# A change to a kernel

A Trainium2 kernel in Tile. Each change is traced through the code before it is run; then its result is given, and at the end why.

## The inputs

From the reference program:

~~~python
D_MODEL = 1024
BATCH = 1
SEQ = 1024
DEPTH = 1
DEC_BATCH = 8
DEC_SEQ = 16
PAST_LEN = 512
CHUNK = 64
EPS = 1e-6
A_CHUNK = 128
A_GROUPS = 8
A_WIDTH = D_MODEL
A_GDIM = A_WIDTH // A_GROUPS
B_HEADS = 4
B_DK = 256
B_DV = 512
B_QK = B_HEADS * B_DK
B_V = B_HEADS * B_DV
ROPE_BASE = 10000.0
SPLITS = (A_WIDTH, 2 * A_WIDTH, 2 * A_WIDTH + B_QK, 2 * A_WIDTH + 2 * B_QK,
          2 * A_WIDTH + 2 * B_QK + B_V, 2 * A_WIDTH + 2 * B_QK + 2 * B_V)
IN_COLS = 2 * A_WIDTH + 2 * B_QK + 2 * B_V + 2 * D_MODEL
P_HEADS = 8
P_NKEYS = 128
P_EXPERTS = P_NKEYS * P_NKEYS
P_DKEY = 256
P_HALF = P_DKEY // 2
P_TOPK = 16
P_BLOCK = 256
kernel_name = "hybrid_sgu_retention_peer_stream_step"
_drawn_inputs = setup_inputs
def setup_inputs(seed: int = 0) -> dict:
    key = jax.random.key(seed)
    ks = jax.random.split(key, 21)
    f = jnp.float32
    nrm = lambda k, shape, scale: jax.random.normal(k, shape, f) * scale
    return {
        "x_prompt": nrm(ks[0], (BATCH, SEQ, D_MODEL), 1.0),
        "x_sample": nrm(ks[1], (DEC_BATCH, DEC_SEQ, D_MODEL), 1.0),
        "state_ret": nrm(ks[2], (DEPTH, DEC_BATCH, B_HEADS, B_DK, B_DV), 0.1),
        "w_in": nrm(ks[3], (DEPTH, D_MODEL, IN_COLS), D_MODEL ** -0.5),
        "w_s": nrm(ks[4], (DEPTH, A_GROUPS, A_CHUNK, A_CHUNK), A_CHUNK ** -0.5),
        "b_s": 1.0 + nrm(ks[5], (DEPTH, A_GROUPS, A_CHUNK), 0.02),
        "g_sgu": 1.0 + nrm(ks[6], (DEPTH, A_WIDTH), 0.02),
        "w_proj_a": nrm(ks[7], (DEPTH, A_WIDTH, D_MODEL), A_WIDTH ** -0.5),
        "w_proj_b": nrm(ks[8], (DEPTH, B_V, D_MODEL), B_V ** -0.5),
        "b_gate": nrm(ks[9], (DEPTH, 2 * D_MODEL), 0.01),
        "w_out": nrm(ks[10], (DEPTH, D_MODEL, D_MODEL), D_MODEL ** -0.5),
        "g_mix": 1.0 + nrm(ks[11], (DEPTH, D_MODEL), 0.02),
        "g_ffn": 1.0 + nrm(ks[12], (DEPTH, D_MODEL), 0.02),
        "w_query": nrm(ks[13], (DEPTH, D_MODEL, P_HEADS * P_DKEY), D_MODEL ** -0.5),
        "sub_keys_1": nrm(ks[14], (DEPTH, P_NKEYS, P_HALF), P_HALF ** -0.5),
        "sub_keys_2": nrm(ks[15], (DEPTH, P_NKEYS, P_HALF), P_HALF ** -0.5),
        "expert_u": nrm(ks[16], (DEPTH, P_EXPERTS, D_MODEL), D_MODEL ** -0.5),
        "expert_v": nrm(ks[17], (DEPTH, P_EXPERTS, D_MODEL), D_MODEL ** -0.5),
        "g_final": 1.0 + nrm(ks[18], (D_MODEL,), 0.02),
    }
def setup_inputs(seed=0):
    import zlib
    import numpy as np
    out = dict(_drawn_inputs(seed))
    spreads = {}
    factors = {'b_s': 8.0,
     'g_sgu': 2.759,
     'b_gate': 8.0,
     'g_ffn': 8.0,
     'w_query': 4.169,
     'sub_keys_1': 4.204,
     'sub_keys_2': 4.248,
     'expert_u': 4.605,
     'expert_v': 4.128,
     'g_final': 2.899}
    for name, (base, spread) in spreads.items():
        noise = np.random.default_rng([zlib.crc32(name.encode()), seed]).standard_normal(out[name].shape)
        drawn = base * np.exp(spread * noise) if base else spread * noise
        out[name] = __import__('jax').numpy.asarray(drawn.astype(out[name].dtype))
    for name, factor in factors.items():
        out[name] = (out[name] * factor).astype(out[name].dtype)
    return out
~~~

## The kernel

This version passes the check below. Parts that the changes do not touch are left out, as marked.

~~~python
from contextlib import ExitStack
import concourse.bass as bass
import concourse.tile as tile
from concourse import mybir
from concourse._compat import with_exitstack
F32 = mybir.dt.float32
F32R = mybir.dt.float32r
BF16 = mybir.dt.bfloat16
I32 = mybir.dt.int32
U32 = mybir.dt.uint32
AF = mybir.ActivationFunctionType
OP = mybir.AluOpType
AX = mybir.AxisListType
P = 128
D = 1024
KD = D // P
NTILE = 9
HEADS, DK, DV = 4, 256, 512
PH, NKEYS, TOPK = 8, 128, 16
HK = PH * TOPK
NB, LS = 8, 16
PAST = 512
EPS = 1e-6
GAMMA = [1.0 - 2.0 ** (-5.0 - h) for h in range(HEADS)]
U_IN, U_PA, U_PB, U_OUT, U_Q, N_UNITS = 0, 80, 88, 104, 112, 128
C_GMIX, C_GSGU, C_BG, C_SK1, C_SK2 = 0, 8, 16, 32, 160
N_VEC = 288
K_KDP, K_EPP, K_DMP, K_TRI, K_IOTA, K_ID = 0, 4, 8, 520, 648, 776
N_CST = 904
S_KDS, S_EPS, S_DMS, S_TRS = 0, 32, 36, 548
N_SMP = 676
GROUPS = [[0], [1, 2, 3, 4], [5, 6, 7, 8]]
JOBS = [("g", 0), ("p", 1), ("g", 2), ("p", 3), ("g", 4), ("p", 7), ("p", 8), ("g", 5), ("g", 6)]
DENSE = [t for kind, t in JOBS if kind == "p"]
TD = len(DENSE) * P
LT = 16
BE = 4
@with_exitstack
def step_kernel(ctx: ExitStack, tc: tile.TileContext, x, state, wall, wst, bs, rows, vec, cst, smp, cosd, sind, euv,
                eud, evd,
                y_p, y_s, st_p, st_s, sgu_s):
    nc = tc.nc
    ctx.enter_context(tc.manual_schedule())
    const = ctx.enter_context(tc.tile_pool(name="const", bufs=1))
    dr = ctx.enter_context(tc.tile_pool(name="dr", bufs=1, space=bass.MemoryType.DRAM))
    peer = ctx.enter_context(tc.tile_pool(name="peer", bufs=1))
    wp = ctx.enter_context(tc.tile_pool(name="wp", bufs=2))
    trunk_sb, trunk_ps = ExitStack(), ExitStack()
    act = trunk_sb.enter_context(tc.tile_pool(name="act", bufs=1))
    gp = trunk_ps.enter_context(tc.tile_pool(name="gp", bufs=2, space=bass.MemoryType.PSUM))
    sp = trunk_ps.enter_context(tc.tile_pool(name="sp", bufs=4, space=bass.MemoryType.PSUM))
    mm, tr = nc.tensor.matmul, nc.tensor.transpose
    cs = const.tile([P, N_CST], F32, name="cs")
    nc.sync.dma_start(cs, cst)
    vc = const.tile([P, N_VEC], F32, name="vc")
    nc.sync.dma_start(vc, vec)
    ident = cs[:, K_ID:K_ID + P]
    sk = [vc[:, C_SK1:C_SK1 + P], vc[:, C_SK2:C_SK2 + P]]
    hb = const.tile([P, 16], F32, name="hb")
    nc.vector.tensor_scalar(hb, vc[:, C_BG:C_BG + 16], 0.5, None, op0=OP.mult)
    epst = const.tile([P, 1], F32, name="epst")
    nc.vector.memset(epst, EPS)
    gfin = const.tile([P, D], F32, name="gfin")
    nc.sync.dma_start(gfin, row_bcast(rows, 2))
    xsp, tsp, ssp = [], [], []
    for i in range(NTILE):
        xsp.append(dr.tile([P, D], F32, name=f"xsp{i}"))
        tsp.append(dr.tile([P, D], F32, name=f"tsp{i}"))
        ssp.append(dr.tile([P, PH, 2 * P], F32, name=f"ssp{i}"))
    pdr = dr.tile([TD // LT, P, NKEYS * LT], F32, name="pdr")
    iota = const.tile([P, TOPK], BF16, name="iota")
    nc.vector.tensor_copy(iota, cs[:, K_IOTA:K_IOTA + TOPK])
    stsp = [dr.tile([P, 2, DV], F32, name=f"stsp{h}") for h in range(HEADS)]
    order = []
    for g in range(len(GROUPS)):
        for h in range(HEADS):
            for b in (8 + h, 12 + h, 16 + 2 * h, 17 + 2 * h, 24 + 2 * h, 25 + 2 * h):
                order += [U_IN + 2 * b, U_IN + 2 * b + 1]
# ... lines 79 to 86 left out
        order += [U_OUT + i for i in range(8)] + [U_Q + i for i in range(16)]
    per = len(order) // len(GROUPS)
    whole = lambda n: len(GROUPS[n // per]) == 1
    NRAW, NPART, NBK = 2, 3, 3
    wst_ = {"take": 0, "load": 0, "split": 0}
    raws, parts = {}, {}
    def load(n):
        u, whole_tag = order[n], ("wraw", "whi", "wlo")[n % 3]
        t = wp.tile([P, 4, 256], F32, name="wraw", **({"tag": whole_tag} if whole(n) else {}),
                    bufs=NPART if whole(n) and n % 3 else NRAW)
        nc.sync.dma_start(t, wall[u])
        return t
    def take():
        n = wst_["take"]
        wst_["take"] += 1
        while wst_["split"] < min(n + 2, len(order)):
# ... lines 103 to 110 left out
            else:
                hi = wp.tile([P, 4, 256], F32R, name="whi", bufs=NPART)
                lo = wp.tile([P, 4, 256], F32R, name="wlo", bufs=NPART)
# ... lines 114 to 118 left out
    def products(w, a):
        return [(w[0], a[0])] if len(a) == 1 else [(w[0], a[0]), (w[1], a[0]), (w[0], a[1])]
    late = []
    def store(out, src, after=2):
        late.append([after, out, src])
    def flush(all_=False):
        for e in late:
            e[0] -= 1
        while late and (all_ or late[0][0] <= 0):
            _, out, src = late.pop(0)
            nc.sync.dma_start(out, src)
    def mm_us(n, parts=3):
        return n / 2400.0 * (4 if parts == 1 else 1)
    def gemm_f(acts, T, base, nk=2):
        ps = gp.tile([P, 2, 512], F32, name="gps")
# ... lines 134 to 144 left out
    def gemm_t(acts, nt, base):
        ps = gp.tile([P, 4, 256], F32, name="gps")
# ... lines 147 to 157 left out
        return ps[:, :nt]
    def split(parts, src, scale=None):
        if scale is None:
            nc.scalar.copy(parts[0], src)
        else:
            nc.scalar.activation(parts[0], src, AF.Copy, scale=scale)
        if len(parts) == 1:
            return
        if scale is None:
            nc.vector.tensor_tensor(parts[1], src, parts[0].bitcast(F32), op=OP.subtract)
        else:
            nc.vector.scalar_tensor_tensor(parts[1], src, scale, parts[0].bitcast(F32), op0=OP.mult, op1=OP.subtract)
    def sumsq(src, dst):
        junk = gp.tile([P, D], F32, name="gps")
        nc.scalar.activation(junk, src, AF.Square, accum_out=dst)
    def rstd_of(r, ssq, n, bias):
        nc.scalar.activation(r, ssq, AF.Sqrt, scale=1.0 / n, bias=bias)
        nc.vector.reciprocal(r, r)
    def pair_tiles(pool, T, tag, k=KD):
        return [pool.tile([P, k, T], F32R if T > P else F32, name=f"{tag}{j}", tag=f"{tag}{j}")
                for j in range(2 if T > P else 1)]
    def trunk(gi):
        tl = GROUPS[gi]
        nt = len(tl)
        T = nt * P
        sample = tl[0] == 0
        hT = pair_tiles(act, T, "h")
        with tc.tile_pool(name="p0", bufs=1) as pl:
            xt = pl.tile([P, nt, D], F32, name="xt")
            ss = pl.tile([P, 4], F32, name="ss")
# ... lines 188 to 193 left out
            for k in range(KD):
                ps = sp.tile([P, 512], F32, name="sps")
# ... lines 196 to 199 left out
        with tc.tile_pool(name="pm", bufs=1) as pm:
            pb = pm.tile([P, KD, T], F32, name="pb")
            with tc.tile_pool(name="p1", bufs=1) as pl:
                yield from retention(pl, tl, nt, T, sample, hT, pb)
            with tc.tile_pool(name="p2", bufs=1) as pl:
# ... lines 205 to 208 left out
        with tc.tile_pool(name="p3", bufs=1) as py:
            tT = pair_tiles(py, T, "y")
            with tc.tile_pool(name="p4", bufs=1) as pl:
                yield from project(pl, tl, nt, T, mT, tT)
                flush(True)
            with tc.tile_pool(name="p5", bufs=1) as pl:
                yield from query(pl, tl, nt, T, tT)
                flush(True)
    def retention(pl, tl, nt, T, sample, hT, pb):
        cosT = pl.tile([P, T], F32, name="cosT")
        sinT = pl.tile([P, T], F32, name="sinT")
        nc.sync.dma_start(cosT, cosd[:, tl[0] * P:tl[0] * P + T])
        nc.sync.dma_start(sinT, sind[:, tl[0] * P:tl[0] * P + T])
        cos2 = cosT[:, None, :].to_broadcast([P, 2, T])
        sin2 = sinT[:, None, :].to_broadcast([P, 2, T])
        if sample:
            cm = pl.tile([P, S_TRS], F32, name="cm")
            nc.sync.dma_start(cm, smp[:, :S_TRS])
            qm = pl.tile([P, 2, NB, 2 * LS], F32, name="qm")
            nc.vector.memset(qm, 0.0)
        def rotary(ps, name):
            a = pl.tile([P, 2, T], F32, name=name)
            b = pl.tile([P, 2, T], F32, name="rot", tag="sg")
            nc.vector.tensor_tensor(a, ps, cos2, op=OP.mult)
            nc.vector.tensor_tensor(b, ps, sin2, op=OP.mult)
            nc.vector.tensor_tensor(a[:, 0], a[:, 0], b[:, 1], op=OP.subtract)
            nc.vector.tensor_tensor(a[:, 1], a[:, 1], b[:, 0], op=OP.add)
            return a
        def finish(o):
            ybT = pair_tiles(pl, T, "y", 4)
            for i in range(nt):
                ps = sp.tile([P, 4, P], F32, name="sps")
                for k in range(4):
                    tr(ps[:, k], o[:, i, k * P:(k + 1) * P], ident)
                split([t[:, :, i * P:(i + 1) * P] for t in ybT], ps)
            return ybT
        def merge_b(ybT, h):
            for cb in range(4):
                dst = pb[:, 2 * cb:2 * cb + 2]
                if h == HEADS - 1:
                    th = pl.tile([P, 2, T], F32, name="th", tag="sg")
# ... lines 250 to 261 left out
        for h in range(HEADS):
# ... lines 263 to 267 left out
            v = pl.tile([P, nt, DV], F32, name="v")
# ... lines 269 to 271 left out
            sc = pl.tile([P, nt, P], F32, name="sc")
            kt = pl.tile([P, nt, 256], F32, name="kt")
            for i, t in enumerate(tl):
                cols = slice(i * P, (i + 1) * P)
                ps = sp.tile([P, 512], F32, name="sps")
# ... lines 277 to 282 left out
                if t == 0:
                    nc.scalar.copy(kt[:, i], ps[:, P:3 * P])
                    for c in range(2):
                        qv = q[:, c, cols].rearrange("p (b a l) -> p b a l", a=2, l=LS)
                        dv = qm[:, c].rearrange("p (b a) m -> p b a m", a=2)
                        for a in range(2):
                            nc.vector.tensor_copy(dv[:, :, a, a * LS:(a + 1) * LS], qv[:, :, a])
                else:
                    nc.scalar.activation(kt[:, i], ps[:, P:3 * P], AF.Copy, scale=cs[:, K_KDP + h:K_KDP + h + 1])
                yield 0.6
            ss = pl.tile([P, 4], F32, name="ss", bufs=2)
            S = None
            if tl[0] > 1:
                S = pl.tile([P, 2, DV], F32, name="S")
                nc.sync.dma_start(S, stsp[h])
            for i, t in enumerate(tl):
                cols = slice(i * P, (i + 1) * P)
                po = sp.tile([P, DV], F32, name="sps")
                if t == 0:
                    mm(po, sc[:, i], v[:, i], start=True, stop=False)
                    for b in range(NB):
                        c0 = S_KDS + h * NB + b
                        for c in range(2):
                            Sb = pl.tile([P, DV], F32, name="Sb", bufs=6)
                            nc.sync.dma_start(Sb, state[b, h, c * P:(c + 1) * P])
                            kb = pl.tile([P, P], F32, name="kb", bufs=2)
                            nc.scalar.activation(kb, kt[:, i, c * P:(c + 1) * P], AF.Copy, scale=cm[:, c0:c0 + 1])
                            pu = sp.tile([P, DV], F32, name="sps")
                            mm(pu, kb, v[:, i], start=True, stop=True)
                            r = 2 * LS * (b // 2)
                            mm(po[r:r + 2 * LS], qm[:, c, b], Sb, start=False, stop=b % 2 == 1 and c == 1)
                            nc.vector.scalar_tensor_tensor(Sb, Sb, GAMMA[h] ** LS, pu, op0=OP.mult, op1=OP.add)
                            store(st_s[b, h, c * P:(c + 1) * P], Sb, 1)
                        yield 3.5
                else:
                    mm(po, sc[:, i], v[:, i], start=True, stop=S is None)
                    pus = []
                    for c in range(2):
                        pu = sp.tile([P, DV], F32, name="sps")
                        mm(pu, kt[:, i, c * P:(c + 1) * P], v[:, i], start=True, stop=True)
                        pus.append(pu)
                    if S is not None:
                        for c in range(2):
                            mm(po, q[:, c, cols], S[:, c], start=False, stop=c == 1)
                        for c in range(2):
                            nc.vector.scalar_tensor_tensor(S[:, c], S[:, c], GAMMA[h] ** P, pus[c],
                                                           op0=OP.mult, op1=OP.add)
                    else:
                        S = pl.tile([P, 2, DV], F32, name="S")
# ... lines 332 to 340 left out
            rr = pl.tile([P, 4], F32, name="rr", bufs=2)
            ep, e = (cm, S_EPS + h) if sample else (cs, K_EPP + h)
            rstd_of(rr[:, :nt], ss[:, :nt], DV, ep[:, e:e + 1])
            for j in range(2):
                ps = yield from gemm_t(hT, nt, U_IN + 2 * (24 + 2 * h + j))
                sg = pl.tile([P, nt, 256], F32, name="sg", tag="sg")
# ... lines 347 to 354 left out
    def gating(pl, tl, nt, T, sample, hT, pb):
        va = pl.tile([P, nt, D], F32, name="va")
        wsb = {}
        if sample:
            trs = pl.tile([P, P], F32, name="trs")
            nc.sync.dma_start(trs, smp[:, S_TRS:S_TRS + P])
            w16 = pl.tile([P, 8, LS], F32, name="w16")
            for n in range(NB):
                nc.sync.dma_start(w16[n * LS:(n + 1) * LS], wst[:, :LS, :LS].rearrange("g m n -> m g n"))
        def prefetch_ws(g):
            if g < 8:
                bsb = pl.tile([P, P], F32, name="bsb", bufs=2)
                nc.sync.dma_start(bsb, row_bcast(bs, slice(g, g + 1)))
                ws = pl.tile([P, P], F32, name="ws", bufs=2)
                if sample:
                    r16 = lambda a: a.rearrange("p (b l) -> p b l", l=LS)
                    nc.vector.tensor_tensor(r16(ws), r16(trs), w16[:, g, None, :].to_broadcast([P, NB, LS]), op=OP.mult)
                else:
                    nc.sync.dma_start(ws, wst[g])
                    nc.vector.tensor_tensor(ws, ws, cs[:, K_TRI:K_TRI + P], op=OP.mult)
                wsb[g] = ws, bsb
# ... lines 376 to 380 left out
        ss = pl.tile([P, 4], F32, name="ss")
# ... lines 382 to 385 left out
        if sample:
            for j in range(2):
                cols = slice(j * 512, (j + 1) * 512)
                grow = pl.tile([P, 512], F32, name="grow", bufs=2)
# ... lines 390 to 393 left out
        for b in range(4):
            ups = yield from gemm_f(hT, T, U_IN + 2 * b)
            for c in range(2):
                g = 2 * b + c
                uT = pl.tile([P, T], F32, name="uT", bufs=2)
# ... lines 399 to 401 left out
                ps = sp.tile([P, 512], F32, name="sps")
                for i, t in enumerate(tl):
                    mm(ps[:, i * P:(i + 1) * P], va[:, i, g * P:(g + 1) * P], ws, start=True, stop=True)
                yt = pl.tile([P, T], F32, name="yt")
# ... lines 406 to 413 left out
        for cb in range(4):
            ps = yield from gemm_f(hT, T, U_IN + 2 * (32 + cb))
            th = []
            for c in range(2):
                j = 2 * cb + c
                th.append(pl.tile([P, T], F32, name="th", tag="uT", bufs=2))
# ... lines 420 to 425 left out
    def project(pl, tl, nt, T, mT, tT):
        grow = pl.tile([P, D], F32, name="grow")
        nc.sync.dma_start(grow, row_bcast(rows, 1))
        x1 = pl.tile([P, nt, D], F32, name="x1")
# ... lines 430 to 435 left out
        ss = pl.tile([P, 4], F32, name="ss")
        for i, t in enumerate(tl):
            sumsq(x1[:, i], ss[:, i:i + 1])
            rstd_of(ss[:, i:i + 1], ss[:, i:i + 1], D, epst)
            tt = pl.tile([P, D], F32, name="tt", bufs=2)
            nc.vector.scalar_tensor_tensor(tt, x1[:, i], ss[:, i:i + 1], grow, op0=OP.mult, op1=OP.mult)
            store(xsp[t], x1[:, i])
            store(tsp[t], tt, 1)
            for j in range(2):
                ps = sp.tile([P, 4, P], F32, name="sps")
# ... lines 446 to 449 left out
    def query(pl, tl, nt, T, tT):
        def scores(h, qh):
            for i, t in enumerate(tl):
                ps = sp.tile([P, 2, P], F32, name="sps")
                for c in range(2):
                    mm(ps[:, c], qh[:, c, i * P:(i + 1) * P], sk[c], start=True, stop=True)
                st = pl.tile([P, 2, P], F32, name="st", bufs=2 * nt)
                nc.scalar.copy(st, ps)
                store(ssp[t][:, h], st.rearrange("p a b -> p (a b)"), 1)
        prev = None
        for h in range(PH):
            qh = pl.tile([P, 2, T], F32, name="qh", bufs=2)
            nc.scalar.copy(qh, (yield from gemm_f(tT, T, U_Q + 2 * h)))
            if prev:
                scores(*prev)
# ... lines 465 to 468 left out
    GB, AHEAD, LAG = 4, 2, 1
    PACE = [4.2]
    ready = set()
    T_ = {}
    def topk_units(kind, t):
        d = T_[t] = {}
        if kind == "g":
            d["x"] = peer.tile([P, D], F32, name="tx", bufs=2)
            nc.sync.dma_start(d["x"], tsp[t])
            d["acc"] = peer.tile([P, D], F32, name="acc", bufs=2)
            nc.sync.dma_start(d["acc"], xsp[t])
            d["idx"] = peer.tile([P, HK], I32, name="idx", bufs=2)
            d["s"] = peer.tile([P, HK], F32, name="sdot", bufs=2)
        d["w"] = peer.tile([P, HK], F32, name="w", bufs=2)
        v12 = peer.tile([P, 2, PH, TOPK], F32, name="v12")
        i12 = peer.tile([P, 2, PH, TOPK], BF16, name="i12")
        tmp = peer.tile([P, P], F32, name="ktmp")
        sc = {}
        def load_s(h):
            if h < PH:
                sc[h] = peer.tile([P, 2 * P], F32, name="s12", bufs=2)
                nc.sync.dma_start(sc[h], ssp[t][:, h])
        def top16(src, tmp, v, ix):
            nc.vector.max(v[:, :8], src)
            nc.vector.max_index(ix[:, :8], v[:, :8], src)
            nc.vector.match_replace(tmp, v[:, :8], src, -3.0e38)
            nc.vector.max(v[:, 8:], tmp)
            nc.vector.max_index(ix[:, 8:], v[:, 8:], tmp)
        load_s(0)
        load_s(1)
        for h in range(PH):
            iu = peer.tile([P, 2, TOPK], U32, name="iu")
            for c in range(2):
                top16(sc[h][:, c * P:(c + 1) * P], tmp, v12[:, c, h], iu[:, c])
            nc.vector.tensor_copy(i12[:, :, h], iu)
            load_s(h + 2)
            yield 2.5
        cand = peer.tile([P, PH, 64], F32, name="cand", tag="oh")
        lo = 0
        for i0, i1, nj in ((0, 1, 16), (1, 4, 8), (4, 8, 4), (8, 16, 1)):
            ni = i1 - i0
            nc.vector.tensor_tensor(cand[:, :, lo:lo + ni * nj].rearrange("p h (i j) -> p h i j", j=nj),
                                    v12[:, 0, :, i0:i1, None].to_broadcast([P, PH, ni, nj]),
                                    v12[:, 1, :, None, :nj].to_broadcast([P, PH, ni, nj]), op=OP.add)
            lo += ni * nj
        vals = peer.tile([P, PH, TOPK], F32, name="vals")
        pos = peer.tile([P, PH, TOPK], U32, name="pos")
        for h in range(PH):
            top16(cand[:, h], tmp[:, :64], vals[:, h], pos[:, h])
# ... lines 518 to 521 left out
        pf, fi = (peer.tile([P, HK], F32, name=n) for n in ("pf", "fi"))
        sh = peer.tile([P, HK], U32, name="sh")
        ij = peer.tile([P, 2, HK], BF16, name="ij")
        ts, stt, tt = nc.vector.tensor_scalar, nc.vector.scalar_tensor_tensor, nc.vector.tensor_tensor
        nc.vector.tensor_copy(pf, pos)
        ts(sh, pos, 3, None, op0=OP.logical_shift_right)
        ts(fi, sh, -1.0, 0.0, op0=OP.add, op1=OP.max)
        ts(sh, pos, 2, None, op0=OP.logical_shift_right)
        stt(fi, sh, -6.0, fi, op0=OP.add, op1=OP.max)
        stt(fi, pf, -48.0, fi, op0=OP.add, op1=OP.max)
        nc.vector.tensor_copy(ij[:, 0], fi)
        tt(pf, pf, fi, op=OP.subtract)
        m = peer.tile([P, HK], F32, name="m", tag="sh")
        for lim, mul, out in ((8.0, 3.0, pf), (4.0, 4.0, pf), (1.0, 8.0, ij[:, 1])):
            ts(m, fi, lim, mul, op0=OP.min, op1=OP.mult)
            tt(out, pf, m, op=OP.subtract)
        yield 2.0
        e = d["e"] = peer.tile([P, 2, HK], F32, name="e12")
        for c in range(2):
            for q in range(2):
                n, hh = HK // 2, PH // 2
                hs = slice(q * n, (q + 1) * n)
                oh = peer.tile([P, n, TOPK], BF16, name="oh")
# ... lines 545 to 550 left out
        if kind == "g":
            stt(m, e[:, 0], float(NKEYS), e[:, 1], op0=OP.mult, op1=OP.add)
            nc.vector.tensor_copy(d["idx"], m)
        w3 = d["w"].rearrange("p (h k) -> p h k", k=TOPK)
        sm = peer.tile([P, PH], F32, name="sm")
        tt(w3, vals, vals[:, :, 0:1].to_broadcast([P, PH, TOPK]), op=OP.subtract)
        nc.scalar.activation(d["w"], d["w"], AF.Exp)
        nc.vector.tensor_reduce(sm, w3, axis=AX.X, op=OP.add)
        nc.vector.reciprocal(sm, sm)
        tt(w3, w3, sm[:, :, None].to_broadcast([P, PH, TOPK]), op=OP.mult)
        yield 1.0
    queue = []
    def dots(t, j, b):
        d = T_[t]
        nc.vector.tensor_tensor_reduce(out=b[:, :D], in0=b[:, :D], in1=d["x"], op0=OP.mult, op1=OP.add,
                                       scale=1.0, scalar=0.0, accum_out=d["s"][:, j:j + 1])
        nc.scalar.activation(d["s"][:, j:j + 1], d["s"][:, j:j + 1], AF.Gelu_apprx_tanh)
        nc.scalar.activation(d["s"][:, j:j + 1], d["s"][:, j:j + 1], AF.Copy, scale=d["w"][:, j:j + 1])
    def gathered(n_left):
        if len(queue) > AHEAD and queue[AHEAD] is not None:
            dots(*queue[AHEAD])
        if len(queue) > AHEAD + LAG:
            last = queue.pop()
            if last is not None:
                t, j, b = last
                d = T_[t]
                nc.vector.scalar_tensor_tensor(d["acc"], b[:, D:], d["s"][:, j:j + 1], d["acc"], op0=OP.mult, op1=OP.add)
                if j == HK - 1:
                    out_norm(d["acc"], d["x"], t)
                    del T_[t]
    def gather(t):
        d = T_[t]
        for j in range(HK):
            b = peer.tile([P, 2 * D], F32, name="gat", bufs=GB)
            nc.gpsimd.indirect_dma_start(out=b, out_offset=None, in_=euv,
                                         in_offset=bass.IndirectOffsetOnAxis(ap=d["idx"][:, j:j + 1], axis=0))
            queue.insert(0, (t, j, b))
            gathered(1)
            yield PACE[0]
    def drain():
        for _ in range(AHEAD + LAG + 1):
            queue.insert(0, None)
            gathered(0)
        queue.clear()
    def expand(t):
        d = T_.pop(t)
        ps = sp.tile([P, 3, P], F32, name="sps")
        tr(ps[:, 0], d["e"][:, 0], ident)
        tr(ps[:, 1], d["e"][:, 1], ident)
        tr(ps[:, 2], d["w"], ident)
        eT = peer.tile([P, 3, P], F32, name="eT")
        nc.scalar.copy(eT, ps)
        io = cs[:, K_IOTA:K_IOTA + P]
        st = None
        def products(c, ab):
            nonlocal st
            if c % 2 == 0:
                st = peer.tile([P, NKEYS, LT], F32, name="gat", bufs=GB)
            for q in range(2):
                ps = sp.tile([P, 4, P], F32, name="sps")
                for j in range(4):
                    mm(ps[:, j], ab[:, 0, 4 * q + j], ab[:, 1, 4 * q + j], start=True, stop=True)
                k = 8 * (c % 2) + 4 * q
                nc.scalar.copy(st[:, :, k:k + 4].rearrange("p e t -> p t e"), ps)
            if c % 2:
                nc.gpsimd.dma_start(pdr[DENSE.index(t) * (P // LT) + c // 2], st.rearrange("p e t -> p (e t)"))
        last = None
        for c in range(2 * P // LT):
            ab = peer.tile([P, 2, 8, P], F32, name="gat", bufs=GB)
            nc.vector.tensor_tensor(ab[:, 1], eT[:, 1, 8 * c:8 * c + 8, None].to_broadcast([P, 8, P]),
                                    io[:, None, :].to_broadcast([P, 8, P]), op=OP.is_equal)
            for j in range(8):
                k = 8 * c + j
                nc.vector.tensor_scalar(ab[:, 0, j], io, eT[:, 0, k:k + 1], eT[:, 2, k:k + 1],
                                        op0=OP.is_equal, op1=OP.mult)
            if last:
                products(*last)
            last = c, ab
            yield 4.0
        products(*last)
    def out_norm(acc, junk, t):
        r = peer.tile([P, 1], F32, name="rfin")
        nc.scalar.activation(junk, acc, AF.Square, accum_out=r)
        rstd_of(r, r, D, epst)
        nc.vector.scalar_tensor_tensor(acc, acc, r, gfin, op0=OP.mult, op1=OP.mult)
        nc.sync.dma_start(y_s if t == 0 else y_p[t - 1], acc)
    expanded = set()
    def jobs():
        pre = None
        for n, (kind, t) in enumerate(JOBS):
            if pre is None:
                while t not in ready:
                    yield None
                pre = topk_units(kind, t)
            for c in pre:
                yield c
            pre = None
            i = 0
            nxt = JOBS[n + 1] if n + 1 < len(JOBS) else (None, None)
            for c in (gather if kind == "g" else expand)(t):
                yield c
                i += 1
                if nxt[1] in ready and i % (4 if kind == "g" else 1) == 0:
                    if pre is None:
                        pre = topk_units(*nxt)
                    next(pre, None)
            if kind == "p":
                expanded.add(t)
            elif nxt[0] != "g":
                drain()
    side = jobs()
    tm = ts = 0.0
    def run_side(limit):
        nonlocal ts
        while ts < limit:
            try:
                c = next(side)
            except StopIteration:
                return
            if c is None:
                ts = limit
                return
            ts += c
    def advance(c):
        nonlocal tm
        tm += c
        flush()
        run_side(tm)
    for gi in range(len(GROUPS)):
        for c in trunk(gi):
            advance(c)
        ready.update(GROUPS[gi])
    trunk_sb.close()
    dq = ctx.enter_context(tc.tile_pool(name="dq", bufs=1))
    dense_sb = ExitStack()
    dt = dense_sb.enter_context(tc.tile_pool(name="dt", bufs=1))
    prep = ExitStack()
    dx = prep.enter_context(tc.tile_pool(name="dx", bufs=2))
    tT = [dt.tile([P, KD, TD], F32R, name=f"tT{j}") for j in range(2)]
    for n, t in enumerate(DENSE):
        xt = dx.tile([P, D], F32, name="dx")
        nc.sync.dma_start(xt, tsp[t])
        for j in range(2):
            ps = sp.tile([P, 4, P], F32, name="sps")
            for k in range(4):
                tr(ps[:, k], xt[:, (4 * j + k) * P:(4 * j + k + 1) * P], ident)
            split([w[:, 4 * j:4 * j + 4, n * P:(n + 1) * P] for w in tT], ps)
    while len(expanded) < len(DENSE):
        c = next(side)
# ... lines 700 to 703 left out
    dp = dense_sb.enter_context(tc.tile_pool(name="dp", bufs=1))
    dps = ctx.enter_context(tc.tile_pool(name="dps", bufs=1, space=bass.MemoryType.PSUM))
    outs = [(n, j) for j in range(2) for n in range(len(DENSE))]
    held, blocked = outs[:6], outs[6:]
    res = {o: dps.tile([P, 512], F32, name=f"res{o[0]}{o[1]}") for o in held}
    oacc = {o: dq.tile([P, 512], F32, name=f"oacc{o[0]}{o[1]}") for o in blocked}
    eu, ev, G, raw = {}, {}, {}, {}
    pt = None
    def fetch(e):
        if e < NKEYS:
            for name, src in (("eu", eud), ("ev", evd)):
                raw[name, e] = wp.tile([P, D], F32, name="wraw", bufs=NRAW)
                nc.sync.dma_start(raw[name, e], src[e].rearrange("p k e -> p (k e)") if name == "eu" else src[e])
    def split_u(e):
        if e < NKEYS:
            eu[e] = [wp.tile([P, D], F32R, name=n, bufs=NPART) for n in ("whi", "wlo")]
            split(eu[e], raw.pop(("eu", e)))
    def split_v(e):
        r = raw.pop(("ev", e))
        ev[e] = []
        for j in range(2):
            h = [dp.tile([P, 512], F32R, name=f"ev{j}{m}", bufs=(2, NBK + 1)[j]) for m in range(2)]
            split(h, r[:, 512 * j:512 * j + 512])
            ev[e].append(h)
    def value(ps, o, e, start, stop):
        n, j = o
        g, w = [p[:, n * P:(n + 1) * P] for p in G[e]], ev[e][j]
        pr = [(g[0], w[0]), (g[0], w[1]), (g[1], w[0])]
        for i, (x, y) in enumerate(pr):
            mm(ps, x, y, start=start and i == 0, stop=stop and i == 2)
    def block(o, es):
        ps = dps.tile([P, 512], F32, name="blk")
        for e in es:
            value(ps, o, e, e == es[0], e == es[-1])
        if es[0] == 0:
            nc.vector.tensor_copy(oacc[o], ps)
        else:
            nc.vector.tensor_tensor(oacc[o], oacc[o], ps, op=OP.add)
# ... lines 742 to 745 left out
    for e in range(NKEYS + 1):
        if e < NKEYS:
            if e % BE == 0:
                pt = dp.tile([P, TD // LT, BE, LT], F32, name="pt", bufs=2)
                nc.sync.dma_start(pt.rearrange("p c e t -> p c (e t)"),
                                  pdr[:, :, e * LT:(e + BE) * LT].rearrange("c p f -> p c f"))
            ps = dps.tile([P, TD], F32, name="S")
# ... lines 753 to 760 left out
            a = dp.tile([P, TD], F32, name="a", bufs=2)
# ... lines 762 to 764 left out
            G[e] = [dp.tile([P, TD], F32R, name=f"g{m}", bufs=NBK + 1) for m in range(2)]
# ... lines 766 to 769 left out
        if e:
            for o in held:
                value(res[o], o, e - 1, e == 1, e == NKEYS)
            if e % NBK == 0 or e == NKEYS:
                es = list(range((e - 1) // NBK * NBK, e))
                if len(blocked) > 0:
                    block(blocked[0], es)
                if len(blocked) > 1:
                    todo.append((blocked[1], es))
            advance(us)
    while todo:
        block(*todo.pop())
    dense_sb.close()
    dx = ctx.enter_context(tc.tile_pool(name="dz", bufs=2))
    for n, t in enumerate(DENSE):
        xt = dx.tile([P, D], F32, name="dx")
        nc.sync.dma_start(xt, xsp[t])
        for j in range(2):
            h = slice(512 * j, 512 * j + 512)
            nc.vector.tensor_tensor(xt[:, h], xt[:, h], oacc[n, j] if (n, j) in oacc else res[n, j], op=OP.add)
        out_norm(xt, dx.tile([P, D], F32, name="djunk"), t)
    run_side(1e9)
def row_bcast(a, r, cols=None):
    v = a[r] if cols is None else a[r, cols]
    return bass.AP(tensor=v.tensor, offset=v.offset, ap=[[0, P]] + [list(p) for p in v.ap])
def constants():
    import numpy as np
# ... lines 797 to 799 left out
    same = (m[:, None] // LS) == (m[None, :] // LS)
    tri = m[None, :] >= m[:, None]
    for h in range(HEADS):
        g = GAMMA[h]
        c[:, K_KDP + h] = g ** (P - 1 - m) / 16
        c[:, K_EPP + h] = EPS / g ** (2 * (m + 1))
        c[:, K_DMP + h * P:K_DMP + (h + 1) * P] = np.where(tri, g ** (-(m[:, None] + 1)) / 16, 0)
        for b in range(NB):
            d[:, S_KDS + h * NB + b] = np.where(m // LS == b, g ** (LS - 1 - m % LS) / 16, 0)
        d[:, S_EPS + h] = EPS / g ** (2 * (m % LS + 1))
        d[:, S_DMS + h * P:S_DMS + (h + 1) * P] = np.where(tri & same, g ** (-(m[:, None] % LS + 1)) / 16, 0)
    c[:, K_TRI:K_TRI + P] = tri
    d[:, S_TRS:S_TRS + P] = tri & same
    c[:, K_IOTA:K_IOTA + P] = m
# ... lines 814 to 816 left out
    ang = (pos.astype(np.float32)[None, :] * inv[:, None]).astype(f)
    return [v.astype(np.float32) for v in (c, d, np.cos(ang), np.sin(ang))]
def units(w):
    r, c = w.shape
    return w.reshape(r // 512, 4, P, c // 256, 256).transpose(3, 0, 2, 1, 4).reshape(-1, P, 4, 256)
_OUTS = [((8, P, D), "float32"), ((P, D), "float32"), ((HEADS, DK, DV), "float32"),
         ((NB, HEADS, DK, DV), "float32"), ((P, D), "float32")]
_SHAPES = [(1, 1024, D), (NB, LS, D), (1, 1, HEADS, DK, DV), (1, NB, HEADS, DK, DV), (1, NB, LS, D)]
def kernel(**inputs):
# ... lines 826 to 847 left out
    for name, v in ins.items():
        v = np.ascontiguousarray(v)
        arrays[f"in_{name}_dram"] = v
        args.append(nc.dram_tensor(f"in_{name}_dram", v.shape, mybir.dt.from_np(v.dtype), kind="ExternalInput").ap())
    for i, (shape, dtype) in enumerate(_OUTS):
        dt = mybir.dt.from_np(np.dtype(dtype))
        args.append(nc.dram_tensor(f"out_{i}_dram", shape, dt, kind="ExternalOutput").ap())
# ... lines 855 to 859 left out
~~~

## The check

Each version is built for the chip and then run in the instruction-level simulator with its race detector on. The run must end, and the outputs must be finite and agree with the reference within bounds. A version can fail by a data race, a semaphore race, a deadlock, NaN or inf, wrong values, a read of memory that it has not written, or a refusal by the build. The simulator fills memory that was never written with NaN and refuses most reads of bytes that still belong to an earlier tile. Tile gives a tile its slot at its first write; tiles of one tag take their slots in the order in which the code first writes them, while other ready work may be reordered; a deadlock over slots is found when the kernel is built.

## Change 1, to the kernel above

~~~diff
--- before.py
+++ after.py
@@ -30,8 +30,8 @@
 S_KDS, S_EPS, S_DMS, S_TRS = 0, 32, 36, 548
 N_SMP = 676
 GROUPS = [[0], [1, 2, 3, 4], [5, 6, 7, 8]]
-JOBS = [("g", 0), ("p", 1), ("g", 2), ("p", 3), ("g", 4), ("p", 7), ("p", 8), ("g", 5), ("g", 6)]
-DENSE = [t for kind, t in JOBS if kind == "p"]
+GATHER, DENSE = [0, 1, 2, 5, 6], [3, 4, 7, 8]
+LATE = [t for t in DENSE if t in GROUPS[-1]]
 TD = len(DENSE) * P
 LT = 16
 BE = 4
@@ -60,8 +60,6 @@
     nc.vector.tensor_scalar(hb, vc[:, C_BG:C_BG + 16], 0.5, None, op0=OP.mult)
     epst = const.tile([P, 1], F32, name="epst")
     nc.vector.memset(epst, EPS)
-    gfin = const.tile([P, D], F32, name="gfin")
-    nc.sync.dma_start(gfin, row_bcast(rows, 2))
     xsp, tsp, ssp = [], [], []
     for i in range(NTILE):
         xsp.append(dr.tile([P, D], F32, name=f"xsp{i}"))
@@ -69,7 +67,7 @@
         ssp.append(dr.tile([P, PH, 2 * P], F32, name=f"ssp{i}"))
     pdr = dr.tile([TD // LT, P, NKEYS * LT], F32, name="pdr")
     iota = const.tile([P, TOPK], BF16, name="iota")
-    nc.vector.tensor_copy(iota, cs[:, K_IOTA:K_IOTA + TOPK])
+    nc.scalar.mul(iota, cs[:, K_IOTA:K_IOTA + TOPK], -1.0)
     stsp = [dr.tile([P, 2, DV], F32, name=f"stsp{h}") for h in range(HEADS)]
     order = []
     for g in range(len(GROUPS)):
@@ -224,6 +222,13 @@
         if sample:
             cm = pl.tile([P, S_TRS], F32, name="cm")
             nc.sync.dma_start(cm, smp[:, :S_TRS])
+            Sbs = {}
+            def load_state(n):
+                for m in range(n if n > 6 else 0, min(n + 1, HEADS * NB * 2)):
+                    Sbs[m] = pl.tile([P, DV], F32, name="Sb", bufs=12)
+                    j, c = divmod(m, 2)
+                    nc.sync.dma_start(Sbs[m], state[j % NB, j // NB, c * P:(c + 1) * P])
+            load_state(5)
             qm = pl.tile([P, 2, NB, 2 * LS], F32, name="qm")
             nc.vector.memset(qm, 0.0)
         def rotary(ps, name):
@@ -303,8 +308,8 @@
                     for b in range(NB):
                         c0 = S_KDS + h * NB + b
                         for c in range(2):
-                            Sb = pl.tile([P, DV], F32, name="Sb", bufs=6)
-                            nc.sync.dma_start(Sb, state[b, h, c * P:(c + 1) * P])
+                            load_state(2 * (h * NB + b) + c + 6)
+                            Sb = Sbs.pop(2 * (h * NB + b) + c)
                             kb = pl.tile([P, P], F32, name="kb", bufs=2)
                             nc.scalar.activation(kb, kt[:, i, c * P:(c + 1) * P], AF.Copy, scale=cm[:, c0:c0 + 1])
                             pu = sp.tile([P, DV], F32, name="sps")
@@ -312,7 +317,7 @@
                             r = 2 * LS * (b // 2)
                             mm(po[r:r + 2 * LS], qm[:, c, b], Sb, start=False, stop=b % 2 == 1 and c == 1)
                             nc.vector.scalar_tensor_tensor(Sb, Sb, GAMMA[h] ** LS, pu, op0=OP.mult, op1=OP.add)
-                            store(st_s[b, h, c * P:(c + 1) * P], Sb, 1)
+                            nc.gpsimd.dma_start(st_s[b, h, c * P:(c + 1) * P], Sb)
                         yield 3.5
                 else:
                     mm(po, sc[:, i], v[:, i], start=True, stop=S is None)
@@ -455,7 +460,11 @@
                     mm(ps[:, c], qh[:, c, i * P:(i + 1) * P], sk[c], start=True, stop=True)
                 st = pl.tile([P, 2, P], F32, name="st", bufs=2 * nt)
                 nc.scalar.copy(st, ps)
-                store(ssp[t][:, h], st.rearrange("p a b -> p (a b)"), 1)
+                st = st.rearrange("p a b -> p (a b)")
+                if t in LATE:
+                    top_keys(t, h, st)
+                else:
+                    store(ssp[t][:, h], st, 1)
         prev = None
         for h in range(PH):
             qh = pl.tile([P, 2, T], F32, name="qh", bufs=2)
@@ -470,6 +479,23 @@
     PACE = [4.2]
     ready = set()
     T_ = {}
+    def top16(src, tmp, v, ix):
+        nc.vector.max(v[:, :8], src)
+        nc.vector.max_index(ix[:, :8], v[:, :8], src)
+        nc.vector.match_replace(tmp, v[:, :8], src, -3.0e38)
+        nc.vector.max(v[:, 8:], tmp)
+        nc.vector.max_index(ix[:, 8:], v[:, 8:], tmp)
+    early = {}
+    def top_keys(t, h, src):
+        if t not in early:
+            early[t] = (peer.tile([P, 2, PH, TOPK], F32, name="v12", bufs=1 + len(LATE)),
+                        peer.tile([P, 2, PH, TOPK], BF16, name="i12", bufs=1 + len(LATE)))
+        v12, i12 = early[t]
+        tmp = peer.tile([P, P], F32, name="ktmp")
+        iu = peer.tile([P, 2, TOPK], U32, name="iu")
+        for c in range(2):
+            top16(src[:, c * P:(c + 1) * P], tmp, v12[:, c, h], iu[:, c])
+        nc.vector.tensor_copy(i12[:, :, h], iu)
     def topk_units(kind, t):
         d = T_[t] = {}
         if kind == "g":
@@ -479,30 +505,20 @@
             nc.sync.dma_start(d["acc"], xsp[t])
             d["idx"] = peer.tile([P, HK], I32, name="idx", bufs=2)
             d["s"] = peer.tile([P, HK], F32, name="sdot", bufs=2)
-        d["w"] = peer.tile([P, HK], F32, name="w", bufs=2)
-        v12 = peer.tile([P, 2, PH, TOPK], F32, name="v12")
-        i12 = peer.tile([P, 2, PH, TOPK], BF16, name="i12")
-        tmp = peer.tile([P, P], F32, name="ktmp")
+        d["w"] = peer.tile([P, HK], F32, name="w", bufs=3)
         sc = {}
         def load_s(h):
             if h < PH:
                 sc[h] = peer.tile([P, 2 * P], F32, name="s12", bufs=2)
                 nc.sync.dma_start(sc[h], ssp[t][:, h])
-        def top16(src, tmp, v, ix):
-            nc.vector.max(v[:, :8], src)
-            nc.vector.max_index(ix[:, :8], v[:, :8], src)
-            nc.vector.match_replace(tmp, v[:, :8], src, -3.0e38)
-            nc.vector.max(v[:, 8:], tmp)
-            nc.vector.max_index(ix[:, 8:], v[:, 8:], tmp)
-        load_s(0)
-        load_s(1)
-        for h in range(PH):
-            iu = peer.tile([P, 2, TOPK], U32, name="iu")
-            for c in range(2):
-                top16(sc[h][:, c * P:(c + 1) * P], tmp, v12[:, c, h], iu[:, c])
-            nc.vector.tensor_copy(i12[:, :, h], iu)
-            load_s(h + 2)
-            yield 2.5
+        if t not in early:
+            load_s(0)
+            load_s(1)
+            for h in range(PH):
+                top_keys(t, h, sc[h])
+                load_s(h + 2)
+                yield 2.5
+        v12, i12 = early.pop(t)
         cand = peer.tile([P, PH, 64], F32, name="cand", tag="oh")
         lo = 0
         for i0, i1, nj in ((0, 1, 16), (1, 4, 8), (4, 8, 4), (8, 16, 1)):
@@ -514,6 +530,7 @@
         vals = peer.tile([P, PH, TOPK], F32, name="vals")
         pos = peer.tile([P, PH, TOPK], U32, name="pos")
         for h in range(PH):
+            tmp = peer.tile([P, P], F32, name="ktmp")
             top16(cand[:, h], tmp[:, :64], vals[:, h], pos[:, h])
             if h % 2:
                 yield 1.5
@@ -566,7 +583,8 @@
                                        scale=1.0, scalar=0.0, accum_out=d["s"][:, j:j + 1])
         nc.scalar.activation(d["s"][:, j:j + 1], d["s"][:, j:j + 1], AF.Gelu_apprx_tanh)
         nc.scalar.activation(d["s"][:, j:j + 1], d["s"][:, j:j + 1], AF.Copy, scale=d["w"][:, j:j + 1])
-    def gathered(n_left):
+    ends = []
+    def gathered():
         if len(queue) > AHEAD and queue[AHEAD] is not None:
             dots(*queue[AHEAD])
         if len(queue) > AHEAD + LAG:
@@ -576,8 +594,12 @@
                 d = T_[t]
                 nc.vector.scalar_tensor_tensor(d["acc"], b[:, D:], d["s"][:, j:j + 1], d["acc"], op0=OP.mult, op1=OP.add)
                 if j == HK - 1:
-                    out_norm(d["acc"], d["x"], t)
+                    ends.append([3, out_norm(d["acc"], d["x"], t)])
                     del T_[t]
+        for e in ends:
+            e[0] -= 1
+        if ends and ends[0][0] == 0:
+            ends.pop(0)[1]()
     def gather(t):
         d = T_[t]
         for j in range(HK):
@@ -585,12 +607,12 @@
             nc.gpsimd.indirect_dma_start(out=b, out_offset=None, in_=euv,
                                          in_offset=bass.IndirectOffsetOnAxis(ap=d["idx"][:, j:j + 1], axis=0))
             queue.insert(0, (t, j, b))
-            gathered(1)
+            gathered()
             yield PACE[0]
     def drain():
-        for _ in range(AHEAD + LAG + 1):
+        for _ in range(AHEAD + LAG + 4):
             queue.insert(0, None)
-            gathered(0)
+            gathered()
         queue.clear()
     def expand(t):
         d = T_.pop(t)
@@ -598,8 +620,10 @@
         tr(ps[:, 0], d["e"][:, 0], ident)
         tr(ps[:, 1], d["e"][:, 1], ident)
         tr(ps[:, 2], d["w"], ident)
-        eT = peer.tile([P, 3, P], F32, name="eT")
-        nc.scalar.copy(eT, ps)
+        eT = peer.tile([P, 4, P], F32, name="eT")
+        nc.scalar.mul(eT[:, :2], ps[:, :2], -1.0)
+        nc.scalar.copy(eT[:, 2], ps[:, 2])
+        nc.scalar.mul(eT[:, 3], ps[:, 2], -1.0)
         io = cs[:, K_IOTA:K_IOTA + P]
         st = None
         def products(c, ab):
@@ -621,43 +645,68 @@
                                     io[:, None, :].to_broadcast([P, 8, P]), op=OP.is_equal)
             for j in range(8):
                 k = 8 * c + j
-                nc.vector.tensor_scalar(ab[:, 0, j], io, eT[:, 0, k:k + 1], eT[:, 2, k:k + 1],
-                                        op0=OP.is_equal, op1=OP.mult)
+                if j % 2:
+                    nc.vector.tensor_scalar(ab[:, 0, j], io, eT[:, 0, k:k + 1], eT[:, 2, k:k + 1],
+                                            op0=OP.is_equal, op1=OP.mult)
+                else:
+                    nc.scalar.activation(ab[:, 0, j], io, AF.Square, scale=-1.0, bias=eT[:, 0, k:k + 1])
+                    nc.scalar.activation(ab[:, 0, j], ab[:, 0, j], AF.Relu, scale=eT[:, 3, k:k + 1],
+                                         bias=eT[:, 2, k:k + 1])
             if last:
                 products(*last)
             last = c, ab
             yield 4.0
         products(*last)
     def out_norm(acc, junk, t):
-        r = peer.tile([P, 1], F32, name="rfin")
+        r = peer.tile([P, 1], F32, name="rfin", bufs=2)
         nc.scalar.activation(junk, acc, AF.Square, accum_out=r)
         rstd_of(r, r, D, epst)
-        nc.vector.scalar_tensor_tensor(acc, acc, r, gfin, op0=OP.mult, op1=OP.mult)
-        nc.sync.dma_start(y_s if t == 0 else y_p[t - 1], acc)
+        nc.sync.dma_start(junk, row_bcast(rows, 2))
+        def end():
+            nc.vector.scalar_tensor_tensor(acc, acc, r, junk, op0=OP.mult, op1=OP.mult)
+            nc.sync.dma_start(y_s if t == 0 else y_p[t - 1], acc)
+        return end
     expanded = set()
     def jobs():
-        pre = None
-        for n, (kind, t) in enumerate(JOBS):
-            if pre is None:
-                while t not in ready:
-                    yield None
-                pre = topk_units(kind, t)
-            for c in pre:
-                yield c
-            pre = None
-            i = 0
-            nxt = JOBS[n + 1] if n + 1 < len(JOBS) else (None, None)
-            for c in (gather if kind == "g" else expand)(t):
-                yield c
-                i += 1
-                if nxt[1] in ready and i % (4 if kind == "g" else 1) == 0:
-                    if pre is None:
-                        pre = topk_units(*nxt)
-                    next(pre, None)
-            if kind == "p":
-                expanded.add(t)
-            elif nxt[0] != "g":
-                drain()
+        left, wait = list(GATHER), [t for t in DENSE]
+        cur = pre = gen = None
+        while left or wait or cur or gen or pre is not None:
+            due = next((t for t in wait if t in ready), None)
+            if gen is None and due is not None:
+                gen = "p", due, topk_units("p", due)
+            if gen is None and left and left[0] in ready and pre is None and len(T_) < 2 and not ends:
+                gen = "g", left[0], topk_units("g", left.pop(0))
+            if gen:
+                kind, t, units = gen
+                n = 1 if kind == "p" and t in LATE else 4
+                c = None
+                for _ in range(n if cur is None else 1):
+                    c = next(units, None)
+                    if c is None:
+                        break
+                    yield c
+                if c is None:
+                    gen = None
+                    if kind == "g":
+                        pre = t
+                    else:
+                        drain()
+                        for c in expand(t):
+                            yield c
+                        wait.remove(t)
+                        expanded.add(t)
+            if cur is None and pre is not None:
+                cur, pre = gather(pre), None
+            if cur:
+                for _ in range(4 if gen is None or gen[1] not in LATE else 1):
+                    c = next(cur, None)
+                    if c is None:
+                        cur = None
+                        break
+                    yield c
+            elif gen is None and pre is None:
+                yield None
+        drain()
     side = jobs()
     tm = ts = 0.0
     def run_side(limit):
@@ -696,7 +745,7 @@
                 tr(ps[:, k], xt[:, (4 * j + k) * P:(4 * j + k + 1) * P], ident)
             split([w[:, 4 * j:4 * j + 4, n * P:(n + 1) * P] for w in tT], ps)
     while len(expanded) < len(DENSE):
-        c = next(side)
+        c = next(side) or 0.0
         ts += c
         tm += c
     prep.close()
@@ -787,7 +836,7 @@
         for j in range(2):
             h = slice(512 * j, 512 * j + 512)
             nc.vector.tensor_tensor(xt[:, h], xt[:, h], oacc[n, j] if (n, j) in oacc else res[n, j], op=OP.add)
-        out_norm(xt, dx.tile([P, D], F32, name="djunk"), t)
+        out_norm(xt, dx.tile([P, D], F32, name="djunk"), t)()
     run_side(1e9)
 def row_bcast(a, r, cols=None):
     v = a[r] if cols is None else a[r, cols]
@@ -810,7 +859,7 @@
         d[:, S_DMS + h * P:S_DMS + (h + 1) * P] = np.where(tri & same, g ** (-(m[:, None] % LS + 1)) / 16, 0)
     c[:, K_TRI:K_TRI + P] = tri
     d[:, S_TRS:S_TRS + P] = tri & same
-    c[:, K_IOTA:K_IOTA + P] = m
+    c[:, K_IOTA:K_IOTA + P] = -m
     c[:, K_ID:K_ID + P] = np.eye(P)
     pos = np.concatenate([PAST + np.arange(P) % LS, np.arange((NTILE - 1) * P)]).astype(f)
     inv = (1.0 / 10000.0 ** (np.arange(P) / (P - 1.0))).astype(np.float32)
~~~

### Trace

1. The diff in order.
 - JOBS becomes GATHER [0,1,2,5,6] and DENSE [3,4,7,8]; LATE is [7,8].
 - `gfin` goes; `iota` is made by `nc.scalar.mul(..., -1.0)`.
 - Retention (sample): tag `Sb` gets 12 slots, `load_state` prefetches, and `st_s` is stored from gpsimd.
 - Query: tiles 7 and 8 go to `top_keys` instead of `ssp`; `early` is new, `v12` and `i12` now have 3 slots, and `w` has 3.
 - `ktmp` is taken per head in the candidate loop.
 - `ends` delays the tail of `out_norm`; `drain` runs 7 trips.
 - `expand`: `eT` has 4 rows and even j goes to ScalarE.
 - `out_norm` loads the gain row into `junk`; `rfin` has 2 slots.
 - `jobs` is rewritten; `next(side) or 0.0`; the last `out_norm` is called with `()`.
 - K_IOTA holds -m.

2. Left out in part: constants, gating, gemm_f, gemm_t, kernel, merge_b, project, query, retention, step_kernel's own body, take, topk_units, trunk. The one-hot lines in topk_units and the end of `query` are not guessed at.

3. Sign of the iota. `iota` = -1 · (-m) = m in bf16, exact to 15, so users of `iota` see the old values. In `expand`, `io` is -m and `eT[:, :2]` is -e. Odd j: -m == -e holds exactly when m == e, and zero against negative zero compares equal as floats. `ab[:, 1]` compares `eT[:, 1]` (negated) with `io`, which is consistent.

4. Even j. Square gives (m + (-e))² = (m-e)². Relu takes scale -w and bias w, so w - w·sq. At sq = 0 it is w; at sq = 1 it is exactly 0; at sq ≥ 4 it is negative and clamps to 0. w is a softmax value, never negative. ScalarE's scale and bias may both be [128,1] pointer operands (the Trainium skill, ScalarE: Activation LUTs). Row 3 is written by `nc.scalar.mul(eT[:, 3], ps[:, 2], -1.0)` before its use. Both halves of the product agree with the old code.

5. `load_state`. The first call has n=5: range(0, 6), six tiles. The next call, h=0 b=0 c=0, has n=6. Is 6 > 6? No, so range(0, 7): tiles 0..5 are loaded a second time along with 6. Does this break anything? Thirteen tiles are written in 12 slots. The first six have one accessor each, their DMA, so the thirteenth can take a slot once that DMA has finished; Tile makes it wait. `Sbs[0..5]` now name the second copies, with the same data. It is waste, not a fault. Then n=7 loads 7; a middle trip, h=2 b=0 c=0, has n=38 and pops 32; the last has n=69 with range(69, 64) empty and pops 63. Index: m=32, j=16, state[0, 2], equal to b=0, h=2. Seven tiles are wanted at a time, leaving five slots for stores in flight.

6. The store of Sb. `nc.gpsimd.dma_start(st_s[...], Sb)` comes directly after the vector write in program order, and Tile adds the wait. Both sides are F32, with no PSUM operand. Can gpsimd's queue deadlock between these stores and gathers? Each waits only on instructions earlier in code order, so no cycle forms.

7. Queue and drain. After a gather the queue holds at most three entries, so a fourth `gat` tile fits in GB=4. Drain from [j, j-1, j-2]: the first None gives dots(j-1) and pops j-2; the second gives dots(j) and pops j-1; the third pops j. When j is 127, `ends` gets 3 there, falls to 2 in the same call, and reaches 0 two calls later, the fifth of seven. A drain in mid-gather merely empties the queue, and `cur` continues with new entries. `expand` then finds every gather buffer read.

8. Slots of `tx`, `acc`, `idx` and `sdot`, two each. A new "g" needs `len(T_) < 2` and `not ends`. With `cur` in T_, the new one is second. When the old one is popped, its x and acc live on in `end`, and `ends` blocks a third until the end has run. An old tile whose last entries are unpopped still counts in T_. So at most two are live. `w`: two gathers plus one "p" is three, matching 3.

9. `out_norm`. Square writes `junk`, then the DMA overwrites it with the gain row, then `end` reads it. All touch the same Tile tile, so the DMA waits for Square and `end` for the DMA. The dots that read `d["x"]` precede it. In the final loop each `out_norm(...)()` runs at once; a side `r` still pending holds one `rfin` slot and the other serves the loop, since slots come from whatever is free.

10. `v12`/`i12`. Tiles 7 and 8 are begun in group 2's query while one side unit may hold another: three live, three slots. `early[t]` exists before `early.pop(t)` in both paths: for 5, `top_keys` makes it at h=0; for 7, query filled it, and `ready` is updated only after trunk(2) ends. `ktmp` and `iu` have one slot, but neither is used past a yield now: the candidate loop takes a fresh `ktmp` for each head, so trunk's `top_keys` cannot steal one in use. This removes the cross-generator hazard a single held `tmp` would have had.

11. `e12`, `vals` and `pos` have one slot. Only one `gen` exists, and for "p" the expand runs fully before another starts. The transposes read `d["e"]` before any rewrite.

12. Progress of `jobs`. First trips: nothing ready gives `yield None` and `run_side` returns. With 0 ready: gen, then pre=0, tested by `is not None`, then cur. Can it idle for ever? Idle needs cur, gen and pre empty; T_ then holds at most one unpopped gather, and `ends` was cleared within the 128 later calls, so `left` proceeds. In the `expanded` loop all tiles are ready, and "p" is taken first whenever gen is None. `sp` is still open there. At the end the last `drain()` finishes tile 6.

13. `pdr` uses `DENSE.index(t)`, and the final stage uses the same DENSE for tsp, xsp and y. `ssp[7]` and `ssp[8]` are neither written nor read.

14. Space. v12 +2048, i12 +1024, w +512, eT +512, rfin +32; gfin -4096: net +32 bytes in the long-lived pools. `Sb` adds 12288 bytes only for the sample group, whose T is 128 against 512 elsewhere. The full total cannot be formed from the printed lines.

15. Weighing. No certain fault was found. The double load in step 5 is redundant but ordered. The riskiest new access is the gain row written into `d["x"]` while later work wants that slot; `len(T_) < 2 and not ends` closes it. Remaining doubt lies in unseen lines and the space total. The forecast is that the version passes.

Verdict before the run: it passes the check (chance of passing: 83 in 100).

### Result

The version passed the check.

## Why change 1 passed

A near version deadlocked:

~~~text
DeadlockException: Deadlock detected!
Tile gat_25752 (needed by I-25755, InstDMACopy from kernel.py::607) is waiting for a slot of tag 'gat' (without tag= or offset=, a tile's tag is its name) of pool 'peer' (bufs=4); all of that tag's slots are held by gat_25589, gat_25597, gat_25628, gat_25742.
Tile tx_25684 (needed by I-25685, InstDMACopy from kernel.py::503) is waiting for a slot of tag 'tx' (without tag= or offset=, a tile's tag is its name) of pool 'peer' (bufs=2); all of that tag's slots are held by tx_13858, tx_20682.
[cut]
~~~

From that version to this one:

~~~diff
--- before.py
+++ after.py
@@ -507,5 +507,4 @@
             d["s"] = peer.tile([P, HK], F32, name="sdot", bufs=2)
         d["w"] = peer.tile([P, HK], F32, name="w", bufs=3)
-        tmp = peer.tile([P, P], F32, name="ktmp")
         sc = {}
         def load_s(h):
@@ -532,4 +531,5 @@
         pos = peer.tile([P, PH, TOPK], U32, name="pos")
         for h in range(PH):
+            tmp = peer.tile([P, P], F32, name="ktmp")
             top16(cand[:, h], tmp[:, :64], vals[:, h], pos[:, h])
             if h % 2:
@@ -671,9 +671,9 @@
         left, wait = list(GATHER), [t for t in DENSE]
         cur = pre = gen = None
-        while left or wait or cur:
+        while left or wait or cur or gen or pre is not None:
             due = next((t for t in wait if t in ready), None)
             if gen is None and due is not None:
                 gen = "p", due, topk_units("p", due)
-            if gen is None and left and left[0] in ready and pre is None:
+            if gen is None and left and left[0] in ready and pre is None and len(T_) < 2 and not ends:
                 gen = "g", left[0], topk_units("g", left.pop(0))
             if gen:
~~~

It holds because a third gather tile cannot be started while an older one still needs its `tx` slot. `tx` has `bufs=2`. `end()` reads `junk`, which is `d["x"]`, and it runs two `gathered()` calls after `del T_[t]`, so a test on `T_` alone would miss it. The guard is `len(T_) < 2 and not ends`.

At a handover the queue holds 125, 126 and 127 of the old tile. When no dense units are running, `cur` takes four steps. The third pops j = 127, deletes the tile from `T_` and leaves its `ends` count at 2; the fourth leaves it at 1. The near version's loop then found `gen is None` and `pre is None` and wrote a third `tx` ahead of that `end()` in code order.

The message shows this: `tx_25684` waits while `tx_13858` and `tx_20682` hold both slots, and `gat_25752` waits on four held slots. The likely link is that the score loads queue on sync behind the `tx` load. The top-16 work on VectorE then waits for the scores. The updates that would free `gat`, and `end()` itself, stand behind that work.

The rule, from the task's text and the message, is that slots go in code order and a cycle is refused at the build. The near version therefore gives no program for the chip.

The trace in hindsight. The forecast was right. Step 8 decided it: it names both halves of the guard and notes that x and acc "live on in `end`". Its count of two live tiles recounts correctly, as do step 7's seven trips, step 5's 38, 63 and 69, and step 14's net of 32 bytes. 

Step 6's "Each waits only on instructions earlier in code order" was asserted rather than traced; the near version shows that a slot wait can point to later code.

Step 10 named a second hazard, a held `ktmp`. The passing version lacks it; whether the cut part of the message names it is unknown.

The result settles the space total left open in step 14. It also settles, for the simulator, the hidden lines set aside in step 2.

To carry over. When a tile's last use is deferred into a closure such as `end()`, check that no further tile of its tag is first written before that closure is called, counting pending closures as well as live table entries against `bufs`.
